# A change to a kernel

A Trainium2 kernel in Tile. Each change is traced through the code before it is run; then its result is given, and at the end why.

## The inputs

From the reference program:

~~~python
D_MODEL = 1024
BATCH = 1
SEQ = 1024
DEPTH = 2
N_MEM = 256
D_MAIN = D_MODEL
N_POOL_GROUPS = 4
POOL_WINDOWS = (2, 4, 8, 16)
POOL_GROUP = D_MAIN // N_POOL_GROUPS
FOX_HEADS = 16
FOX_HEAD_DIM = D_MAIN // FOX_HEADS
MEM_HEADS = 4
MEM_HEAD_DIM = 128
D_MEM = MEM_HEADS * MEM_HEAD_DIM
D_MIX = D_MAIN + D_MEM
D_IN = 2 * D_MIX
N_A = DEPTH // 2
N_B = DEPTH - N_A
Q_BLOCK = 128
ALPHA = (2 * DEPTH) ** 0.25
BETA = (8 * DEPTH) ** -0.25
LN_EPS = 1e-5
DEPTH_2 = 1
MIX_WIDTH = D_MODEL
GMLP_WIDTH = MIX_WIDTH // 2
RWKV_WIDTH = MIX_WIDTH - GMLP_WIDTH
HEAD_DIM = 64
GMLP_HEADS = GMLP_WIDTH // HEAD_DIM
RWKV_HEADS = RWKV_WIDTH // HEAD_DIM
CHUNK = 128
DECAY_LORA = 32
ICLR_LORA = 32
GATE_LORA = 96
RWKV_PROJ = 3 * RWKV_WIDTH + DECAY_LORA + ICLR_LORA + GATE_LORA
IN_WIDTH = 2 * GMLP_WIDTH + RWKV_PROJ
N_GROUPS = 4
EXPERTS_PER_GROUP = 8
N_EXPERTS = N_GROUPS * EXPERTS_PER_GROUP
TOP_K = 2
EXPERT_HIDDEN = 512
MOE_BLOCK = 128
RMS_EPS = 1e-6
GN_EPS = 64e-5
def setup_inputs(seed=0):
    out = dict(first_inputs(seed))
    for name, value in second_inputs(seed + 1).items():
        if name != "x":
            out[name + "_2"] = value
    return out
def setup_inputs(seed=0):
    import zlib
    import numpy as np
    out = dict(_drawn_inputs(seed))
    spreads = {}
    factors = {'mem': 2.888,
     'w_mem_kv': 2.747,
     'pool_scale': 3.359,
     'ada_b_2': 4.137,
     'norm1_g_2': 3.245,
     'gmlp_ln_w_2': 8.0,
     'gmlp_ln_b_2': 8.0,
     'gmlp_bs_2': 3.234,
     'rwkv_w2_2': 8.0,
     'rwkv_k_k_2': 21.809,
     'rwkv_k_a_2': 4.827,
     'rwkv_gn_w_2': 8.0,
     'rwkv_gn_b_2': 39.903,
     'norm2_g_2': 3.248,
     'router_group_b_2': 8.0,
     'router_expert_b_2': 25.15}
    for name, (base, spread) in spreads.items():
        noise = np.random.default_rng([zlib.crc32(name.encode()), seed]).standard_normal(out[name].shape)
        drawn = base * np.exp(spread * noise) if base else spread * noise
        out[name] = __import__('jax').numpy.asarray(drawn.astype(out[name].dtype))
    for name, factor in factors.items():
        out[name] = (out[name] * factor).astype(out[name].dtype)
    return out
~~~

## The kernel

This version passes the check below. Parts that the changes do not touch are left out, as marked.

~~~python
from contextlib import ExitStack
import numpy as np
import concourse.bass as bass
import concourse.tile as tile
from concourse import mybir
F32 = mybir.dt.float32
F32R = mybir.dt.float32r
BF16 = mybir.dt.bfloat16
I32 = mybir.dt.int32
AF = mybir.ActivationFunctionType
ALU = mybir.AluOpType
AX = mybir.AxisListType
PSUM = bass.MemoryType.PSUM
DRAM = bass.MemoryType.DRAM
S = 1024
D = 1024
NT = S // 128
KD = D // 128
ALPHA = 4.0 ** 0.25
# ... lines 20 to 23 left out
FOX_H = 16
# ... lines 25 to 27 left out
class Prog:
# ... lines 29 to 33 left out
        self.items = []
# ... lines 35 to 39 left out
    def pool(self, name, bufs=1, space=None, right=False):
        st = ExitStack()
        kw = {"reuse_waits": "tile", "side": "right" if right else "left"} if space is None else {"space": space}
# ... lines 43 to 45 left out
    def store(self, dst, src):
        self.later.append((self.item + self.lag, dst, src))
    def flush(self, upto=None):
        while self.later and (upto is None or self.later[0][0] <= upto):
            _, dst, src = self.later.pop(0)
            self.nc.sync.dma_start(dst, src)
# ... lines 52 to 55 left out
    def add(self, fn, *specs):
        self.items.append((fn, specs))
    def fence(self, n=0):
        self.items.append((None, n))
    def emit(self):
        specs, fences = [], []
        for fn, ss in self.items:
            if fn is None:
                fences.append(len(specs))
# ... lines 65 to 67 left out
        fences.append(n)
# ... lines 69 to 78 left out
        def split_one():
# ... lines 80 to 82 left out
            ap, cols, eng, *scale = specs[split]
            r = raws.pop(split)[:, :cols]
            if scale:
                row = scale[0]()
                rv = r.rearrange("p (k n) -> p k n", n=512)
                self.nc.gpsimd.tensor_tensor(rv, rv, row.unsqueeze(1).to_broadcast([128, cols // 512, 512]), ALU.mult)
            h = self.hl.tile([128, 1024], F32R, name="wh", tag="wh")[:, :cols]
            l = self.hl.tile([128, 1024], F32R, name="wl", tag="wl")[:, :cols]
            p = ap.shape[0]
            self.nc.scalar.copy(h[:p], r[:p])
# ... lines 93 to 96 left out
        for fn, ss in self.items:
# ... lines 98 to 117 left out
        self.items = []
    def mm3(self, ps, ah, al, bh, bl, start, stop):
        mm = self.nc.tensor.matmul
        mm(ps, ah, bh, start=start, stop=False)
        mm(ps, ah, bl, start=False, stop=False)
        mm(ps, al, bh, start=False, stop=stop)
    def split(self, h, l, src, eng="v"):
        self.nc.scalar.copy(h, src)
        e = self.nc.gpsimd if eng == "g" else self.nc.vector
        e.tensor_tensor(l, src, h.bitcast(F32), ALU.subtract)
    def bank(self):
        return self.ps1.tile([128, 512], F32, name="mm", tag="mm")
    def banks2(self):
        return self.ps2.tile([128, 1024], F32, name="at", tag="at")
    def weave(self, dense, side, per=1):
        k = 0
        for d, (fn, specs) in enumerate(dense):
            self.add(fn, *specs)
            c = 0
            while k < len(side) and side[k][0] <= d and c < per:
                self.add(side[k][1])
                k += 1
                c += 1
        for s in side[k:]:
            self.add(s[1])
    def setup(self):
# ... lines 144 to 153 left out
        self.small = self.pool("small", 4)
# ... lines 155 to 157 left out
        self.ident = c.tile([128, 128], F32, name="ident")
# ... lines 159 to 161 left out
        nc.gpsimd.affine_select(self.ident, ones, pattern=[[1, 128]], base=0, channel_multiplier=-1,
# ... lines 163 to 165 left out
        self.dram = self.pool("dram", 1, DRAM)
        self.x1d = self.dram.tile([S, D], F32, name="x1d")
        self.x2d = self.dram.tile([S, D], F32, name="x2d")
# ... lines 169 to 173 left out
    def load_xt(self, src, j):
        if j < KD:
            h, q = divmod(j, 4)
            t = self.ld.tile([128, 1024], F32, name="ld", tag="ld", bufs=6)
            self.lds[j] = tv = t.rearrange("p (k n) -> p k n", k=2)
            self.nc.sync.dma_start(tv, src[:, 2 * q:2 * q + 2, h * 512:(h + 1) * 512])
    def split_xt(self, j):
        h, q = divmod(j, 4)
        self.split(self.xh[h][:, 2 * q:2 * q + 2], self.xl[h][:, 2 * q:2 * q + 2], self.lds.pop(j))
    def proj(self, spec, evac, M=128):
        hold = {}
        def half(h):
            wh, wl = hold["w"]
            ps = self.bank()[:M]
            for k in range(KD):
                self.mm3(ps, wh[:, k], wl[:, k], self.xh[h][:, k], self.xl[h][:, k], k == 0, k == KD - 1)
            evac(h, ps)
        def first(w):
            hold["w"] = [t.rearrange("p (k n) -> p k n", k=KD) for t in w]
            half(0)
        return [(first, [spec]), (lambda: half(1), [])]
    def mem_kv(self, first, between):
        nc = self.nc
        self.kvd = self.dram.tile([128, 4, 1024], F32, name="kvd")
# ... lines 198 to 210 left out
        def mk(l, h, wt):
            wh, wl = [t.rearrange("p (k n) -> p k n", k=KD) for t in wt]
            ps = self.bank()[:, :NM]
            for k in range(KD):
                self.mm3(ps, wh[:, k], wl[:, k], self.memh[:, k], self.meml[:, k], k == 0, k == KD - 1)
            s = slice(h * NM, (h + 1) * NM)
            self.split(w[l][:, 0, s], w[l][:, 1, s], ps)
        hold = {}
        def mv(l, c, wt):
            wh, wl = [t.rearrange("p (k n) -> p k n", k=2) for t in wt]
            if c == 0:
                hold["ps"] = [self.bank() for _ in range(2)]
            for m in range(2):
                for j in range(2):
                    k = 2 * c + j
                    s = slice(m * 128, (m + 1) * 128)
                    self.mm3(hold["ps"][m], self.memh[:, k, s], self.meml[:, k, s], wh[:, j], wl[:, j],
                             k == 0, k == KD - 1)
            if c == 3:
                for m in range(2):
                    s = slice(m * 512, (m + 1) * 512)
                    self.split(w[l][:, 2, s], w[l][:, 3, s], hold["ps"][m])
# ... lines 233 to 236 left out
        for l in range(2):
            for c in range(8):
# ... lines 239 to 242 left out
                if n == 0:
                    self.add(first)
# ... lines 245 to 254 left out
    def mem_attention(self, l):
        nc = self.nc
        scale = 128.0 ** -0.5
        q, sg, P, PT = {}, {}, {}, {}
# ... lines 259 to 269 left out
        def logits(u):
# ... lines 271 to 273 left out
            for t in range(4):
                s = slice(t * 128, (t + 1) * 128)
                self.mm3(ps[:, t], qh[:, s], ql[:, s], self.mkh[:, hd], self.mkl[:, hd], True, True)
            st = self.small.tile([128, 16], F32, name="mst", tag="mst")
            nc.vector.reduce_max(st[:, 0:4], ps, axis=AX.X)
            nc.vector.tensor_scalar(st[:, 4:8], st[:, 0:4], -scale, None, ALU.mult)
            p = self.mp.tile([128, 4, NM], F32, name="P", tag="P", bufs=2)
            for t in range(4):
                nc.scalar.activation(p[:, t], ps[:, t], AF.Exp, bias=st[:, 4 + t:5 + t], scale=scale,
                                     accum_out=st[:, 8 + t:9 + t])
            nc.vector.reciprocal(st[:, 12:16], st[:, 8:12])
            for t in range(4):
                nc.vector.tensor_scalar(p[:, t], p[:, t], st[:, 12 + t:13 + t], None, ALU.mult)
            P[u] = p
        def turn(u):
            p = P.pop(u)
            ps = self.banks2().rearrange("p (m s) -> p m s", m=2)
            for m in range(2):
                for t in range(4):
                    nc.tensor.transpose(ps[:, m, t * 128:(t + 1) * 128], p[:, t, m * 128:(m + 1) * 128], self.ident)
# ... lines 294 to 296 left out
            PT[u] = (th, tl)
        def values(u):
            hd, h = u
            th, tl = PT.pop(u)
            ps = self.bank()
            for m in range(2):
                s = slice(hd * 128, (hd + 1) * 128)
                self.mm3(ps, self.mvh[:, m, s], self.mvl[:, m, s], th[:, m], tl[:, m], m == 0, m == 1)
            if h == 0:
                if hd == 0:
                    self.ymem = []
                self.ymem.append(self.y_tile())
            self.y_out(self.mp, self.ymem[hd], h, ps, 0.5, sg.pop(u))
        dense = []
        for hd in range(MEM_H):
            dense += self.proj((self.i["w_in"][l, 8 + hd], 1024, "g"), q_evac(hd))
            dense += self.proj((self.i["w_in"][l, 20 + hd], 1024, "g"), g_evac(hd))
        units = [(hd, h) for hd in range(MEM_H) for h in range(2)]
        side = []
        for n in range(len(units) + 2):
            fs = []
            if n < len(units):
                fs.append(lambda u=units[n]: logits(u))
            if 0 <= n - 1 < len(units):
                fs.append(lambda u=units[n - 1]: turn(u))
            if 0 <= n - 2 < len(units):
                fs.append(lambda u=units[n - 2]: values(u))
            hd, h = units[min(n, len(units) - 1)]
            side.append((4 * hd + 2 * h + 1, lambda fs=fs: [f() for f in fs]))
        dense[1:3] = dense[2:0:-1]
        return dense, side
    def silu2(self, pool, ps, bufs):
        nc = self.nc
        sg = pool.tile([128, 512], F32, name="sg", tag="sg", bufs=bufs)
        nc.scalar.activation(sg, ps, AF.Tanh, scale=0.5)
        nc.vector.scalar_tensor_tensor(sg, sg, 1.0, ps, op0=ALU.add, op1=ALU.mult)
        return sg
    def y_tile(self):
        return (self.yp.tile([128, 1024], F32R, name="yh", tag="yh"),
                self.yp.tile([128, 1024], F32R, name="yl", tag="yl"))
    def y_out(self, pool, y, h, ps, scale, sg):
        t = pool.tile([128, 512], F32, name="y32", tag="y32", bufs=1)
        self.nc.vector.scalar_tensor_tensor(t, ps, scale, sg, op0=ALU.mult, op1=ALU.mult)
        c = slice(h * 512, (h + 1) * 512)
        self.split(y[0][:, c], y[1][:, c], t, "g")
    def out_group(self, wname, l, g, ys, first, last=None, row=None):
        nc = self.nc
        hold = {}
        def quantum(i, half):
            ps = self.bank()
            for k in range(4):
                wh, wl = hold[half][k // 2]
                yh, yl = ys()[k]
                s = slice(i * 128, (i + 1) * 128)
                self.mm3(ps, yh[:, s], yl[:, s], wh[:, k % 2], wl[:, k % 2], k == 0, k == 3)
            r = self.r[i][:, half * 512:(half + 1) * 512]
            if first:
                nc.vector.scalar_tensor_tensor(r, r, ALPHA, ps, op0=ALU.mult, op1=ALU.add)
            else:
                nc.vector.tensor_tensor(r, ps, r, ALU.add)
            if last is not None and half == 1:
                last(i)
        def start(i, half, w0, w1):
            hold[half] = [[t.rearrange("p (k n) -> p k n", k=2) for t in w] for w in (w0, w1)]
            quantum(i, half)
        def item(i, half):
            if i:
                return (lambda: quantum(i, half), [])
            ap = self.i[wname][l, g, half] if l is not None else self.i[wname][g, half]
            ex = [] if row is None else [lambda: row()[:, half * 512:(half + 1) * 512]]
            return (lambda w0, w1: start(i, half, w0, w1), [(ap[0], 1024, "g", *ex), (ap[1], 1024, "g", *ex)])
        if last is None:
            return [item(i, half) for half in range(2) for i in range(NT)]
        order = [(i + j, half) for i in (0, 6) for half in range(2) for j in range(2)]
        order[4:4] = [(i, half) for i in range(2, 6) for half in range(2)]
        return [item(i, half) for i, half in order]
    def out_rows(self, items, fs, more=()):
        done = [2, 3] + [2 * i + 1 for i in range(2, 6)] + [14, 15]
        todo = [(done[i] + lag, i, lambda i=i, f=f: f(i), ()) for lag, f in fs for i in range(NT)]
        todo += [(n - 0.5, 0, it[0], it[1]) for n, it in enumerate(items)]
        todo += [(len(items) + 1.2 + 2 * n, 0, it[0], it[1]) for n, it in enumerate(more)]
        for n, _, f, specs in sorted(todo, key=lambda t: t[:2]):
            if n == len(items) - 2.5:
                self.add(f, *specs)
                self.fence(2)
            else:
                self.add(f, *specs)
    def cumsum(self, out, x, keep, tot):
        V = self.nc.vector
        runs = lambda t: t.rearrange("p (a b) -> p a b", b=32)
        V.memset(keep, 1.0)
        V.memset(runs(keep)[:, :, 0:1], 0.0)
        V.tensor_tensor_scan(out, keep, x, 0.0, op0=ALU.mult, op1=ALU.add)
        V.memset(tot, 0.0)
        V.tensor_tensor_scan(tot[:, 1:], runs(keep)[:, :, 1], runs(out)[:, :, 31], 0.0, op0=ALU.mult, op1=ALU.add)
        V.tensor_tensor(runs(out), runs(out), tot[:, :32].unsqueeze(2).to_broadcast([tot.shape[0], 32, 32]), ALU.add)
    def row(self, pool, src, name):
        t = pool.tile([128, src.shape[-1]], F32, name=name)
        self.nc.sync.dma_start(t, bass.AP(tensor=src.tensor, offset=src.offset, ap=[[0, 128], [1, src.shape[-1]]]))
# ... lines 396 to 398 left out
    def layer_norm(self, i):
        nc = self.nc
        r = self.r[i]
        st = self.small.tile([128, 18], F32, name="lst", tag="lst")
# ... lines 403 to 410 left out
    def norm_unit(self, i):
        r, st = self.r[i], self.lst[i]
        self.nc.scalar.activation(r, r, AF.Identity, bias=st[:, 17:18], scale=st[:, 15:16])
# ... lines 414 to 417 left out
    def turn_rows(self, i, src):
        nc = self.nc
        h, o = divmod(i, 4)
        s = slice(o * 128, (o + 1) * 128)
        ps = self.banks2().rearrange("p (k t) -> p k t", k=KD)
        for k in range(KD):
            nc.tensor.transpose(ps[:, k], src[:, k * 128:(k + 1) * 128], self.ident)
        self.split(self.xh[h][:, :, s], self.xl[h][:, :, s], ps)
    def layer0(self):
# ... lines 427 to 460 left out
        ymem = lambda: self.ymem
        U, PM, SG = {}, {}, {}
        self.ymain = {}
        def u_evac(g, j):
            w = W[g]
            def f(h, ps):
# ... lines 467 to 472 left out
                nc.scalar.copy(u[:, 16:], ps)
# ... lines 474 to 496 left out
        def mix(g, w):
            wh, wl = [t.rearrange("p (k n) -> p k n", k=2) for t in w]
            for j in range(2):
                self.ymain[2 * g + j] = self.y_tile()
            for h in range(2):
                for j in range(2):
                    y = self.ymain[2 * g + j]
                    ph, pl = PM[g, h]
                    ps = self.bank()
                    s = slice(j * 128, (j + 1) * 128)
                    for k in range(2):
                        self.mm3(ps, wh[:, k, s], wl[:, k, s], ph[:, k], pl[:, k], k == 0, k == 1)
                    c = 2 * g + j
                    self.y_out(self.pg, y, h, ps, self.psc[:, c:c + 1], SG.pop((g, j, h)))
        def ug(g):
            it = []
            for j in range(2):
                it += self.proj((self.i["w_in"][0, 2 * g + j], 1024, "g"), u_evac(g, j))
            for j in range(2):
                it += self.proj((self.i["w_in"][0, 12 + 2 * g + j], 1024, "g"), g_evac(g, j))
            return it
# ... lines 518 to 520 left out
        L = u[0] + self.out_group("w_out", 0, 0, ymem, True) + [mixitem(0)] + u[1] + [mixitem(1)] + u[2][:2]
        L += self.out_group("w_out", 0, 1, lambda: [self.ymain[k] for k in range(4)], False)
        L += u[2][2:] + [mixitem(2)] + u[3] + [mixitem(3)]
        for it in L:
            self.add(it[0], *it[1])
# ... lines 526 to 533 left out
        d, self.side = self.mem_attention(1)
        self.first, self.rest = d[:2], d[2:]
        def scale(i):
            self.norm_scale(i)
            self.store(self.x1d[i * 128:(i + 1) * 128], self.r[i])
        og = self.out_group("w_out", 0, 2, lambda: [self.ymain[k] for k in range(4, 8)], False, self.layer_norm)
        self.out_rows(og, [(1, self.norm_unit), (2, scale), (5, lambda i: self.turn_rows(i, self.r[i]))], self.first)
        self.add(lambda: self.close("ln", "r"))
    def layer1_proj(self):
        nc = self.nc
        dt = self.dram.tile
        self.qd = dt([8, 2, 128, S], F32, name="qd")
        self.kd = dt([8, 2, 128, S], F32, name="kd")
        self.vd = dt([NT, 128, FOX_H, 128], F32, name="vd")
        self.gd = dt([8, 128, S], F32, name="gd")
        self.ncd = dt([FOX_H, S], F32, name="ncd")
# ... lines 550 to 554 left out
        self.weave(self.rest, [(k - 2, f) for k, f in self.side])
# ... lines 556 to 559 left out
        hold = {}
        def qk_evac(dst, p, scale):
            def f(h, ps):
                if h == 0:
                    hold["t"] = [self.st.tile([128, S], F32R, name=f"qk{a}", tag=f"qk{a}", bufs=2) for a in "hl"]
                th, tl = hold["t"]
                c = slice(h * 512, (h + 1) * 512)
                nc.scalar.activation(th[:, c], ps, AF.Copy, scale=scale)
                nc.vector.scalar_tensor_tensor(tl[:, c], ps, scale, th[:, c].bitcast(F32), op0=ALU.mult, op1=ALU.subtract)
# ... lines 569 to 577 left out
        def f_evac(h, ps):
            st = self.st
            if h == 0:
                self.fb = st.tile([16, 1], F32, name="fb")
                nc.sync.dma_start(self.fb, self.i["b_forget"])
                hold["f"] = st.tile([16, S], F32, name="fe")
                hold["c"] = [st.tile([16, S], F32, name=f"c{a}") for a in range(2)]
            nc.scalar.activation(hold["c"][0][:, h * 512:h * 512 + 512], ps, AF.Identity, bias=self.fb)
        def f_tail():
            x, m, e = hold["c"] + [hold["f"]]
            nc.vector.tensor_scalar(m, x, 0.0, None, ALU.min)
            nc.vector.scalar_tensor_tensor(e, m, 2.0, x, op0=ALU.mult, op1=ALU.subtract)
            nc.scalar.activation(e, e, AF.Exp)
            nc.scalar.activation(e, e, AF.Ln, bias=1.0)
        def f_scan():
            x, m, e = hold["c"] + [hold["f"]]
# ... lines 594 to 597 left out
        def v_group(g):
            hold = {}
            def quantum(i):
                h, o = divmod(i, 4)
                s = slice(o * 128, (o + 1) * 128)
                ps = self.bank()[:, :256]
                for k in range(KD):
                    wh, wl = hold["w"][k // 4]
                    self.mm3(ps, self.xh[h][:, k, s], self.xl[h][:, k, s], wh[:, k % 4], wl[:, k % 4],
                             k == 0, k == KD - 1)
                v = self.st.tile([128, 4, 2, 64], F32R, name="vst", tag="vst", bufs=3)
                self.split(v[:, :, 0], v[:, :, 1], ps.rearrange("p (a b) -> p a b", a=4))
                self.store(self.vd[i][:, 4 * g:4 * g + 4], v.rearrange("p a b c -> p a (b c)").bitcast(F32))
            def start(w0, w1):
                hold["w"] = [[t.rearrange("p (k n) -> p k n", k=4) for t in w] for w in (w0, w1)]
                quantum(0)
            it = [(start, [(self.i["w_v"][g, c], 1024, "g") for c in range(2)])]
            return it + [(lambda i=i: quantum(i), []) for i in range(1, NT)]
        dense = self.proj((self.i["w_f"], KD * 16, "g"), f_evac, M=16)
        for p in range(8):
            dense += self.proj((self.i["w_in"][1, p], 1024, "g"), qk_evac(self.qd, p, -0.125))
        for p in range(8):
            dense += self.proj((self.i["w_k"][p], 1024, "g"), qk_evac(self.kd, p, 1.0))
        for g in range(4):
            dense += v_group(g)
        for p in range(8):
            dense += self.proj((self.i["w_in"][1, 12 + p], 1024, "g"), g_evac(p))
        ad = {}
        def mod_load(m):
            if m < 48:
                n, j = divmod(m, 4)
                ad[m] = t = self.st.tile([128, 2, 512], F32, name="ad", tag="ad", bufs=3)
                nc.sync.dma_start(t, self.i["ada_w"][n, j].rearrange("p (k n) -> p k n", k=2))
        def mod_unit(n, j):
# ... lines 632 to 640 left out
            n, j = divmod(m, 4)
            t = ad.pop(m)
            if j == 0:
                hold["mb", n] = b = st.tile([1, 512], F32, name="mb", tag="mb", bufs=3)
                nc.sync.dma_start(b, self.i["ada_b"][:, n * 512:(n + 1) * 512])
            for a in range(2):
                k = 2 * j + a
                s = self.cc[:, k:k + 1]
                if k == 0:
                    hold["acc"] = st.tile([128, 512], F32, name="acc", tag="acc", bufs=2)
                    nc.vector.tensor_scalar(hold["acc"], t[:, a], s, None, ALU.mult)
                else:
                    nc.vector.scalar_tensor_tensor(hold["acc"], t[:, a], s, hold["acc"], op0=ALU.mult, op1=ALU.add)
            mod_load(m + 3)
            if j == 3:
                hold["accs"] = hold.get("accs", []) + [(n, hold["acc"])]
        def mod_sum():
            n, acc = hold["accs"].pop(0)
            ps = self.bank()[:1]
            nc.tensor.matmul(ps, self.ones[:, 0:1], acc, start=True, stop=True)
            b = hold["mb", n]
            nc.vector.tensor_tensor(b, ps, b, ALU.add)
            self.store(self.modd[:, n * 512:(n + 1) * 512], b)
        side = [(2, f_tail), (5, f_scan)]
        for m in range(49):
            side.append((4 + m, lambda m=m: mod_unit(*divmod(m, 4))))
            if m and m % 4 == 0:
                side.append((6 + m, mod_sum))
        side.sort(key=lambda t: t[0])
        self.weave(dense, side, 2)
        self.add(lambda: self.close("st", "xt"))
# ... lines 672 to 678 stand in the diff
            self.r = [rp.tile([128, D], F32, name=f"r{i}") for i in range(NT)]
            self.fx = self.pool("fx")
            ib = self.fx.tile([128, 128], BF16, name="identb")
            nc.vector.tensor_copy(ib, self.ident)
            mb = self.fx.tile([128, 128], BF16, name="maskb")
            zero = self.fx.tile([128, 128], BF16, name="zerob")
            nc.vector.memset(zero, 0.0)
            nc.gpsimd.affine_select(mb, zero, pattern=[[-1, 128]], base=0, channel_multiplier=1,
                                    compare_op=ALU.is_ge, fill=MASKED)
            self.identb, self.maskb = ib, mb
        def load_r():
            for i in range(NT):
                nc.sync.dma_start(self.r[i], self.x1d[i * 128:(i + 1) * 128])
        def load_head(hd):
            p, e = divmod(hd, 2)
            s = slice(64 * e, 64 * e + 64)
            fx = self.fx
            A[hd] = a = fx.tile([128, S], F32R, name="qa", tag="qa", bufs=2)
            B[hd] = b = fx.tile([128, S], F32R, name="kb", tag="kb", bufs=2)
            C[hd] = c = fx.tile([64, S], F32R, name="kc", tag="kc", bufs=2)
            V[hd] = v = fx.tile([128, NT, 128], F32R, name="vv", tag="vv", bufs=2)
            nc.sync.dma_start(a[0:64].bitcast(F32), self.qd[p, 0, s])
            nc.sync.dma_start(a[64:128].bitcast(F32), self.qd[p, 1, s])
            nc.sync.dma_start(b[0:64].bitcast(F32), self.kd[p, 0, s])
            nc.sync.dma_start(b[64:128].bitcast(F32), self.kd[p, 0, s])
            nc.sync.dma_start(c.bitcast(F32), self.kd[p, 1, s])
            nc.sync.dma_start(v.bitcast(F32), self.vd[:, :, hd].rearrange("i p c -> p i c"))
            NCB[hd] = n = fx.tile([128, S], F32, name="ncb", tag="ncb", bufs=2)
# ... lines 707 to 713 stand in the diff
            ps = self.banks2()
            n = (i + 1) * 128
            qs = slice(i * 128, n)
            a, b, c = A[hd], B[hd], C[hd]
            for n0 in range(0, n, 512):
                n1 = min(n, n0 + 512)
                nc.tensor.matmul(ps[:, n0:n1], a[:, qs], b[:, n0:n1], start=True, stop=False)
                if n1 == n:
                    nc.tensor.matmul(ps[:, n - 128:n], self.identb, self.maskb, start=False, stop=False,
                                     skip_group_check=True)
                nc.tensor.matmul(ps[:, n0:n1], a[0:64, qs], c[:, n0:n1], start=False, stop=True)
            L[u] = ps
        def soft(u):
# ... lines 727 to 747 stand in the diff
            if i % 2 == 0:
                t = {}
                for a in "hl":
                    t[a, 0] = self.fx.tile([128, 4, 256], F32R, name=f"pt{a}0", tag=f"pt{a}0", bufs=2)
                    if i >= 4:
                        t[a, 1] = self.fx.tile([128, 4, 256], F32R, name=f"pt{a}1", tag=f"pt{a}1", bufs=1)
                PT[hd, i // 2] = t
            t = PT[hd, i // 2]
            c = slice((i % 2) * 128, (i % 2) * 128 + 128)
            T[u] = []
            for q in range(2):
                k0, k1 = 4 * q, min(4 * q + 4, i + 1)
                if k1 > k0:
                    T[u].append((t["h", q][:, :k1 - k0, c], t["l", q][:, :k1 - k0, c], ps[:, k0:k1]))
            for h, l, src in T[u]:
                nc.scalar.copy(h, src)
        def turn_l(u):
            for h, l, src in T.pop(u):
                nc.vector.tensor_tensor(l, src, h.bitcast(F32), ALU.subtract)
        def values(hd, b):
            p, e = divmod(hd, 2)
            t = PT.pop((hd, b))
            ps = self.bank()[:, :256]
# ... lines 771 to 777 left out
            if b == 0 and e == 0:
                O[p] = self.fx.tile([128, S], F32, name="oo", tag="oo", bufs=2)
            x = self.fx.tile([64, 256], F32, name="ox", tag="ox", bufs=2)
            X[hd, b] = (ps, x)
        def values_x(hd, b):
            ps, x = X[hd, b]
            nc.scalar.copy(x, ps[64:128])
        def values_o(hd, b):
            p, e = divmod(hd, 2)
            ps, x = X.pop((hd, b))
            nc.vector.tensor_tensor(O[p][64 * e:64 * e + 64, b * 256:b * 256 + 256], ps[0:64], x, ALU.add)
            if b == 3 and e == 1:
                y = self.ymain[p] = self.y_tile()
                o, g = O.pop(p), G.pop(p)
                nc.vector.scalar_tensor_tensor(o, o, 0.5, g, op0=ALU.mult, op1=ALU.mult)
                self.split(y[0], y[1], o, "g")
        self.add(begin)
        self.add(lambda: load_head(0))
        self.add(load_r)
        units = [(hd, i) for hd in range(FOX_H) for i in range(NT)]
        side = []
# ... lines 799 to 815 stand in the diff
            if pv:
                values(pv[0], pv[1] // 2)
            if old:
# ... lines 819 to 832 stand in the diff
                self.add(it[0], *it[1])
        def end_fox():
            self.close("fx")
            self.ln = ln = self.pool("ln", right=True)
            self.gt = self.row(ln, self.i["ln_g"][1], "gt")
            self.bt = self.row(ln, self.i["ln_b"][1], "bt")
            self.g1 = self.row(ln, self.i["norm1_g"], "g1")
            sc = self.row(ln, self.modd[:, D:2 * D], "sc")
            self.b1 = self.row(ln, self.modd[:, 0:D], "b1")
            nc.vector.scalar_tensor_tensor(self.g1, sc, 1.0, self.g1, op0=ALU.add, op1=ALU.mult)
            self.open_xt()
        self.add(end_fox)
        Hn, S2 = {}, {}
        def scale(i):
            self.norm_scale(i)
            self.store(self.x2d[i * 128:(i + 1) * 128], self.r[i])
            Hn[i] = h = self.ln.tile([128, D], F32, name="hn", tag="hn", bufs=3)
            S2[i] = self.rms(h, self.r[i])
        def modulate(i):
            h = Hn[i]
            nc.vector.scalar_tensor_tensor(h, self.r[i], S2[i], self.g1, op0=ALU.mult, op1=ALU.mult)
            nc.gpsimd.tensor_tensor(h, h, self.b1, ALU.add)
        og = self.out_group("w_out", 1, 2, lambda: [self.ymain[k] for k in range(4, 8)], False, self.layer_norm)
        self.out_rows(og, [(1, self.norm_unit), (2, scale), (4, modulate), (6, lambda i: self.turn_rows(i, Hn[i]))])
        self.add(lambda: self.close("ln", "r", "y"))
    def rms(self, tmp, x):
        nc = self.nc
        st = self.small.tile([128, 4], F32, name="rst", tag="rst")
        nc.scalar.activation(tmp, x, AF.Square, accum_out=st[:, 0:1])
# ... lines 862 to 864 left out
    def proj_rows(self, spec, evac):
        hold = {}
        def quantum(i):
            h, o = divmod(i, 4)
            s = slice(o * 128, (o + 1) * 128)
            ps = self.bank()[:, :256]
            for k in range(KD):
                wh, wl = hold["w"][k // 4]
                self.mm3(ps, self.xh[h][:, k, s], self.xl[h][:, k, s], wh[:, k % 4], wl[:, k % 4],
                         k == 0, k == KD - 1)
            evac(i, ps)
        def start(w0, w1):
            hold["w"] = [[t.rearrange("p (k n) -> p k n", k=4) for t in w] for w in (w0, w1)]
            quantum(0)
        it = [(start, [(spec[c], 1024, "g") for c in range(2)])]
        return it + [(lambda i=i: quantum(i), []) for i in range(1, NT)]
    def col(self, pool, name, n=4):
        src = self.i[name]
        t = pool.tile([src.shape[0], src.shape[1]], F32, name=name)
        self.nc.sync.dma_start(t, src)
        return t
    def rwkv_front(self):
        nc = self.nc
        V, G, A = nc.vector, nc.gpsimd, nc.scalar
        dt = self.dram.tile
        sp = {n: dt([8, 128, 4, 128], F32, name=n + "d") for n in ("at", "bt", "kt", "rt", "vt")}
        sp.update({n: dt([4, 128, S], F32, name=n + "d") for n in ("bon", "gate", "E", "k")})
# ... lines 892 to 894 left out
        Z, O = {}, {}
        w = {}
        def begin():
# ... lines 898 to 908 left out
            for e in range(2):
                q = slice(64 * e, 64 * e + 64)
                G.affine_select(lo[q], self.ones[q, 0:64], pattern=[[1, 64]], base=0, channel_multiplier=-1,
                                compare_op=ALU.is_gt, fill=0.0)
                G.affine_select(inc[q], self.ones[q, 0:64], pattern=[[1, 64]], base=0, channel_multiplier=-1,
# ... lines 914 to 929 left out
            G.memset(w["keep"], 1.0)
            G.memset(w["keep"][:, :, 0:1], 0.0)
            w["z1"] = [rw.tile([64, S], F32R, name="z1" + a) for a in "hl"]
            ca = rw.tile([128, 14], F32, name="ca")
            w["ca"] = [ca[:, k:k + 1] for k in range(14)]
        def shift(h, ps, dst, mu, omu, ca):
            c = slice(h * 512, (h + 1) * 512)
            A.activation(dst[:, c], ps, AF.Identity, scale=omu)
# ... lines 938 to 943 left out
        def t4(n, bufs=1):
            return self.rw.tile([128, S], F32, name=n, tag=n, bufs=bufs)
# ... lines 946 to 964 left out
        def l2_evac(h, ps):
            if h == 0:
                w["t2"] = t4("z", 3)
                w["z2"] = [self.rw.tile([96, S], F32R, name="z2" + a, tag=n) for a, n in (("h", "kk"), ("l", "keep"))]
            shift(h, ps, w["t2"][:96], w["mu2"], w["omu2"], w["ca"][13][:96])
            if h == 1:
                t = w["t2"][:96]
                A.activation(t, t, AF.Tanh, scale=0.5)
                V.tensor_scalar(t, t, 0.5, 0.5, ALU.mult, ALU.add)
                self.split(w["z2"][0], w["z2"][1], t)
        def lora(wt, zt, rows, p):
            ps = self.banks2()
            m = slice(p * 128, (p + 1) * 128)
            for h in range(2):
                c = slice(h * 512, (h + 1) * 512)
                self.mm3(ps[:, c], wt[0][rows, m], wt[1][rows, m], zt[0][rows, c], zt[1][rows, c], True, True)
# ... lines 981 to 988 left out
        def blocks(src):
            ps = self.banks2()
            for h in range(2):
                c = slice(h * 512, (h + 1) * 512)
                nc.tensor.matmul(ps[:, c], self.one, src[:, c], start=True, stop=True)
            return ps
        def s_decay(p):
            if p == 0:
                w["E"] = self.iv.tile([128, 2, S], F32, name="E2", tag="LT")
            t = t4("T", 3)
            A.activation(t, lora(w["wa"], w["z1"], slice(0, 32), p), AF.Tanh, bias=w["w0"][:, p:p + 1], scale=0.5)
            a = O["A", p] = self.iv.tile([128, S], F32, name="A", tag="prod", bufs=2)
            A.activation(a, lora(w["wa"], w["z1"], slice(32, 64), p), AF.Tanh, bias=w["a0"][:, p:p + 1], scale=0.5)
# ... lines 1002 to 1005 left out
        def s_square(p):
            sq = O["sq", p] = t4("T", 3)
            A.activation(sq, Z["k", p], AF.Square, scale=w["k_k"][:, p:p + 1])
        def s_norm(p):
            n = O["n", p] = t4("T", 3)
            V.tensor_scalar(n, blocks(O.pop(("sq", p))), 1e-24, None, ALU.max)
        def s_exp(p):
            e = w["E"][:, p % 2]
            ei = O["Ei", p] = t4("Ei", 2)
            A.activation(ei, e, AF.Exp, scale=-1.0)
            A.activation(e, e, AF.Exp)
            n = O["n", p]
            A.activation(n, n, AF.Ln)
            A.activation(n, n, AF.Exp, scale=-0.5)
            V.tensor_copy(self.wC[:, p], chan(e)[:, :, 63])
            out("E", p, e)
        def s_keys(p):
            k, a, e, ei = Z.pop(("k", p)), O.pop(("A", p)), chan(w["E"][:, p % 2]), O.pop(("Ei", p))
            kk = t4("kk")
            V.scalar_tensor_tensor(kk, k, w["k_k"][:, p:p + 1], O.pop(("n", p)), op0=ALU.mult, op1=ALU.mult)
            f = t4("T", 3)
            V.tensor_scalar(f, a, w["k_a"][:, p:p + 1], w["ok_a"][:, p:p + 1], ALU.mult, ALU.add)
            G.tensor_tensor(k, k, f, ALU.mult)
            out("k", p, k)
            at = O["at"] = ot()
            V.scalar_tensor_tensor(chan(at)[:, :, 1:], chan(kk)[:, :, 1:], -1.0, e[:, :, :63], op0=ALU.mult, op1=ALU.mult)
            V.tensor_scalar(chan(at)[:, :, 0:1], chan(kk)[:, :, 0:1], -1.0, None, ALU.mult)
            bt = O["bt"] = ot()
# ... lines 1034 to 1036 left out
            G.tensor_tensor(kt, k, ei, ALU.mult)
# ... lines 1038 to 1040 left out
        def s_gram(p):
            at, bt = O["at"], O["bt"]
# ... lines 1043 to 1048 left out
            V.tensor_tensor(chan(l), ps, self.mlo[:, None, :].to_broadcast([128, 16, 64]), ALU.mult)
            for e in range(2):
                nc.sync.dma_start(self.Ld[p, e].rearrange("c s t -> s c t"), chan(l)[64 * e:64 * e + 64])
        def s_gate(p):
            o = ot()
            A.copy(o, lora(w["g2"], w["z2"], slice(0, 96), p))
            out("gate", p, o)
        def s_load(p):
            O["e"], O["k"] = t4("Ei", 2), t4("Ei", 2)
            nc.sync.dma_start(O["e"], sp["E"][p])
            nc.sync.dma_start(O["k"], sp["k"][p])
        def s_read(p):
            r = Z["r", p]
            pr = O["pr"] = t4("T", 3)
            V.scalar_tensor_tensor(pr, r, w["r_k"][:, p:p + 1], O["k"], op0=ALU.mult, op1=ALU.mult)
            V.tensor_tensor(r, r, O["e"], ALU.mult)
            out("rt", p, r)
        def s_bonus(p):
# ... lines 1067 to 1069 left out
            V.tensor_tensor(o, blocks(O["pr"]), v, ALU.mult)
            out("bon", p, o)
        self.add(begin)
        dense = self.proj((self.i["w_l1"], KD * 64, "g"), l1_evac, M=64)
        zd = lambda n, p: self.proj((self.i["w_z"][4 * "rkv".index(n) + p], 1024, "g"), z_evac(n, p))
        for p in range(4):
            dense += zd("k", p)
        for p in range(4):
            dense += zd("v", p) + zd("r", p)
            if p == 0:
                dense += self.proj((self.i["w_l2"], KD * 96, "g"), l2_evac, M=96)
        side = []
        for p in range(4):
            d = 2 + 2 * p
            for k, f in ((0, s_decay), (1, s_square), (2, s_norm), (2, s_exp), (3, s_keys), (4, s_gram)):
                side.append((d + k, lambda f=f, p=p: f(p)))
            d = 10 + 4 * p + 2 * (p > 0)
            for k, f in ((0 if p else 2, s_load), (3, s_read), (5 if p < 3 else 3, s_bonus)):
                side.append((d + k, lambda f=f, p=p: f(p)))
            side.append((17 + 3 * p, lambda p=p: s_gate(p)))
        return dense, side
    def rwkv_inverse(self):
        nc = self.nc
        V = nc.vector
        dt = self.dram.tile
# ... lines 1095 to 1097 left out
        def begin():
            iv = self.iv
            w["L"] = iv.tile([128, 2, 32, 32], F32, name="LT", tag="LT")
            w["T"] = iv.tile([128, 2, 32, 32], F32, name="TT")
            for b in range(2):
                s = slice(32 * b, 32 * b + 32)
                nc.sync.dma_start(w["L"][:, b], self.Ld[:, :, :, s, s].rearrange("p e c s t -> (p e c) s t"))
# ... lines 1105 to 1107 left out
        def step(t, b):
            T, L = w["T"][:, b], w["L"][:, b]
            pr = self.iv.tile([128, 1024], F32, name="prod", tag="prod", bufs=2)[:, :t * t]
            pr = pr.rearrange("p (c s) -> p c s", c=t)
            lcol = bass.AP(tensor=L.tensor, offset=L.offset + t, ap=[L.ap[0], [0, t], [32, t]])
            V.tensor_tensor(pr, T[:, :t, :t], lcol, ALU.mult)
            V.tensor_reduce(T[:, :t, t], pr, axis=AX.X, op=ALU.add)
        def end():
# ... lines 1116 to 1122 left out
            V.tensor_copy(w["L"][:, 0].rearrange("p t c -> p t c"), w["T"][:, 0].rearrange("p c t -> p t c"))
            nc.sync.dma_start(self.Tnd.rearrange("p e c s t -> (p e c) s t"), w["L"][:, 0])
        return [begin] + [lambda t=t, b=b: step(t, b) for t in range(1, 32) for b in range(2)] + [end]
    def gmlp_proj(self):
# ... lines 1127 to 1137 left out
        it = []
        for n in "vu":
            for g in range(2):
                it += self.proj_rows(self.i["w_z" + n][g], evac(n, g))
        return begin, it
    def gmlp_mix(self):
        nc = self.nc
        w = {}
        def begin():
            self.ya = [self.xt.tile([128, 4, S], F32R, name="ya" + a, tag=f"xh{k}") for k, a in enumerate("hl")]
            w["v"] = [self.xt.tile([128, NT, 512], F32R, name="gv" + a, tag=f"xl{k}") for k, a in enumerate("hl")]
        def cut(i):
            self.split(w["v"][0][:, i], w["v"][1][:, i], self.gv[:, i], "vg"[i % 2])
        def setup():
# ... lines 1152 to 1154 left out
            ws = g.tile([128, 8, 128], F32, name="ws")
            nc.sync.dma_start(ws, self.i["ws"])
            nc.gpsimd.affine_select(ws, ws, pattern=[[0, 8], [1, 128]], base=0, channel_multiplier=-1,
# ... lines 1158 to 1161 left out
        def norm(i):
            v = self.gv[:, i]
            st = self.small.tile([128, 12], F32, name="gst", tag="gst")
            nc.vector.bn_stats(st[:, 0:6], v)
            nc.vector.bn_aggr(st[:, 6:8], st[:, 0:6])
            nc.vector.tensor_scalar(st[:, 8:9], st[:, 7:8], LN_EPS, None, ALU.add)
            self.rsqrt(st[:, 9:10], st[:, 8:9], None)
            nc.vector.scalar_tensor_tensor(v, v, st[:, 6:7], w["lw"], op0=ALU.subtract, op1=ALU.mult)
            nc.vector.scalar_tensor_tensor(v, v, st[:, 9:10], w["lb"], op0=ALU.mult, op1=ALU.add)
# ... lines 1171 to 1186 left out
    def rwkv_merge(self):
        nc = self.nc
        PE = nc.tensor
# ... lines 1190 to 1195 left out
        def tile(n):
            return self.mg.tile([128, 16, 32], F32, name=n, tag=n, bufs=2)
# ... lines 1198 to 1213 left out
        def first(p):
# ... lines 1215 to 1230 left out
    def rwkv_chain(self):
        nc = self.nc
        V, G, PE, A = nc.vector, nc.gpsimd, nc.tensor, nc.scalar
# ... lines 1234 to 1247 left out
        def load(g):
# ... lines 1249 to 1259 left out
            for o in range(2):
                c = 2 * g + o
                M = w["M", c] = cw.tile([128, 8, 2, 64], F32, name="M4", tag="M4", bufs=4)
                for e in range(2):
                    nc.sync.dma_start(M[HI, e::2, 0], sp["at"][g, 64 * e:64 * e + 64, :, 64 * o:64 * o + 64])
                T = w["T", c] = cw.tile([64, 8, 64], F32, name="T2", tag="T2", bufs=4)
# ... lines 1266 to 1305 left out
            t = w["X"] = self.cw.tile([64, 8, 64], F32, name="X", tag="X", bufs=1)
# ... lines 1307 to 1311 left out
        def c2(c):
            ps = self.bank()[HI].rearrange("t (h v) -> t h v", h=8)
            T, X, vu = w.pop(("T", c)), w["X"], w["VU", c]
# ... lines 1315 to 1352 left out
    def rwkv_out(self):
        nc = self.nc
        V, G = nc.vector, nc.gpsimd
# ... lines 1356 to 1389 left out
    def block2(self):
        nc = self.nc
        dense, side = self.rwkv_front()
# ... lines 1393 to 1398 left out
        A = self.add
        nf = len(dense)
        dense = dense + gp
# ... lines 1402 to 1427 left out
        side = [x for _, x in sorted(enumerate(side), key=lambda t: (t[1][0], t[0]))]
# ... lines 1429 to 1453 left out
    def block2_out(self):
        nc = self.nc
        V, G, PE = nc.vector, nc.gpsimd, nc.tensor
# ... lines 1457 to 1475 left out
        def scale(i):
# ... lines 1477 to 1497 left out
        for it in self.out_group("w_out2", None, 0, ya, False, row=gate):
            self.add(it[0], *it[1])
        for _ in range(self.raw2_bufs):
# ... lines 1501 to 1529 left out
        h = pool.tile([128, 1024], F32R, name="wh", tag="wh")
        l = pool.tile([128, 1024], F32R, name="wl", tag="wl")
# ... lines 1532 to 1534 left out
    def route(self):
        nc = self.nc
        V, G, PE, A = nc.vector, nc.gpsimd, nc.tensor, nc.scalar
# ... lines 1538 to 1544 left out
        G.iota(iota, pattern=[[1, 128]], base=0, channel_multiplier=0, allow_small_or_imprecise_dtypes=True)
# ... lines 1546 to 1554 left out
        def T(shape, name, dt=F32):
# ... lines 1556 to 1559 left out
        G.affine_select(up, one, pattern=[[1, 128]], base=0, channel_multiplier=-1, compare_op=ALU.is_gt, fill=0.0)
# ... lines 1561 to 1563 left out
        G.iota(tok, pattern=[[S, 2], [128, NT]], base=1, channel_multiplier=1, allow_small_or_imprecise_dtypes=True)
# ... lines 1565 to 1589 left out
        O = []
# ... lines 1591 to 1673 left out
    def extra_slots(self):
        V, PE = self.nc.vector, self.nc.tensor
# ... lines 1676 to 1699 left out
        ps = self.banks2().rearrange("p (k t) -> p k t", k=KD)
# ... lines 1701 to 1713 left out
        self.nc.scalar.activation(sg, ps, AF.Tanh, scale=0.5)
        self.nc.vector.scalar_tensor_tensor(sg, sg, 1.0, ps, op0=ALU.add, op1=ALU.mult)
        return sg
    def a_up(self, sg, ps):
        self.nc.vector.scalar_tensor_tensor(sg, sg, 0.5, ps, op0=ALU.mult, op1=ALU.mult)
    def a_turn(self, a):
        ps = self.bank().rearrange("p (k t) -> p k t", k=4)
# ... lines 1721 to 1732 left out
        self.nc.vector.scalar_tensor_tensor(y, ps, wt, self.g2row, op0=ALU.mult, op1=ALU.mult)
        return y
    def experts(self):
        nc = self.nc
        X, PG, PU, PD, SG, AT, Y = {}, {}, {}, {}, {}, {}, {}
# ... lines 1738 to 1742 left out
        for _ in range(self.hl_bufs):
            self.moe_split()
        X[0] = self.x_turn(self.xg[0])
# ... lines 1746 to 1785 left out
    def overflow(self):
        nc = self.nc
        V, PE = nc.vector, nc.tensor
# ... lines 1789 to 1822 left out
    def final(self):
        nc = self.nc
        V, G = nc.vector, nc.gpsimd
# ... lines 1826 to 1828 left out
        ys = [[f.tile([128, D], F32, name=f"fy{k}{i}") for k in range(2)] for i in range(NT)]
# ... lines 1830 to 1832 left out
        st = f.tile([128, NT, 4], F32, name="fst")
# ... lines 1834 to 1855 left out
def chunks(w, n):
    K, N = w.shape
    return np.ascontiguousarray(w.reshape(K // 128, 128, N // n, n).transpose(2, 1, 0, 3)).reshape(N // n, 128, -1)
def rows512(w, per):
    K, N = w.shape
# ... lines 1861 to 1941 left out
~~~

## The check

Each version is built for the chip and then run in the instruction-level simulator with its race detector on. The run must end, and the outputs must be finite and agree with the reference within bounds. A version can fail by a data race, a semaphore race, a deadlock, NaN or inf, wrong values, a read of memory that it has not written, or a refusal by the build. The simulator fills memory that was never written with NaN and refuses most reads of bytes that still belong to an earlier tile. Tile gives a tile its slot at its first write; tiles of one tag take their slots in the order in which the code first writes them, while other ready work may be reordered; a deadlock over slots is found when the kernel is built.

## Change 1, to the kernel above

~~~diff
--- before.py
+++ after.py
@@ -672,7 +672,8 @@
     def layer1_fox(self):
         nc = self.nc
         A, B, C, V, NCB, G = {}, {}, {}, {}, {}, {}
-        P, PT, O, L, T, X = {}, {}, {}, {}, {}, {}
+        P, PT, O, L, T, X, SUM = {}, {}, {}, {}, {}, {}, {}
+        rsd = self.dram.tile([FOX_H, 8, 128], F32, name="rsd")
         self.ymain = {}
         def begin():
             rp = self.pool("r", right=True)
@@ -707,7 +708,7 @@
             src = self.ncd[hd:hd + 1]
             nc.sync.dma_start(n, bass.AP(tensor=src.tensor, offset=src.offset, ap=[[0, 128], [1, S]]))
             if e == 0:
-                G[p] = g = fx.tile([128, S], F32, name="gg", tag="gg", bufs=1)
+                G[p] = g = fx.tile([128, S], F32, name="gg", tag="gg", bufs=2)
                 nc.sync.dma_start(g, self.gd[p])
         def qk(u):
             hd, i = u
@@ -727,21 +728,33 @@
             hd, i = u
             n = (i + 1) * 128
             ps = L.pop(u)
-            st = self.small.tile([128, 4], F32, name="fst", tag="fst")
-            p = self.fx.tile([128, S], F32, name="pp", tag="pp", bufs=4)
+            if i == 0:
+                SUM[hd] = self.small.tile([128, 16], F32, name="fst", tag="fst")
+            st = SUM[hd]
+            p = P[u] = self.fx.tile([128, S], F32, name="pp", tag="pp", bufs=3)
             nc.vector.tensor_tensor_reduce(out=p[:, :n], in0=ps[:, :n], in1=NCB[hd][:, :n], scale=1.0, scalar=3e38,
-                                           op0=ALU.add, op1=ALU.min, accum_out=st[:, 0:1])
-            nc.scalar.activation(p[:, :n], p[:, :n], AF.Exp, bias=st[:, 0:1], scale=-1.0, accum_out=st[:, 2:3])
-            P[u] = p, st
-        def norm(u):
-            hd, i = u
-            n = (i + 1) * 128
-            p, st = P[u]
-            nc.vector.reciprocal(st[:, 3:4], st[:, 2:3])
-            nc.gpsimd.tensor_tensor(p[:, :n], p[:, :n], st[:, 3:4].to_broadcast([128, n]), ALU.mult)
+                                           op0=ALU.add, op1=ALU.min, accum_out=st[:, i:i + 1])
+            nc.scalar.activation(p[:, :n], p[:, :n], AF.Exp, bias=st[:, i:i + 1], scale=-1.0,
+                                 accum_out=st[:, 8 + i:9 + i])
+        def sums(hd):
+            st = SUM.pop(hd)
+            p, e = divmod(hd, 2)
+            nc.vector.reciprocal(st[:, 0:8], st[:, 8:16])
+            ps = self.bank()[0:8, 0:128]
+            nc.tensor.transpose(ps, st[:, 0:8], self.ident)
+            t = self.small.tile([8, 128], F32, name="rs8", tag="rs8", bufs=2)
+            nc.scalar.copy(t, ps)
+            nc.sync.dma_start(rsd[hd], t)
+            if e == 0:
+                G["s", p] = self.fx.tile([128, S], F32, name="rs", tag="rs")
+            src = rsd[hd]
+            nc.sync.dma_start(G["s", p][64 * e:64 * e + 64],
+                              bass.AP(tensor=src.tensor, offset=src.offset, ap=[[0, 64], [1, S]]))
+            if e == 1:
+                nc.gpsimd.tensor_tensor(G[p], G[p], G.pop(("s", p)), ALU.mult)
         def turn(u):
             hd, i = u
-            p, _ = P.pop(u)
+            p = P.pop(u)
             ps = self.banks2().rearrange("p (k t) -> p k t", t=128)
             for k in range(i + 1):
                 nc.tensor.transpose(ps[:, k], p[:, k * 128:(k + 1) * 128], self.ident)
@@ -799,17 +812,15 @@
         N = len(units)
         def step(n):
             u = lambda k: units[n - k] if 0 <= n - k < N else None
-            new, old = u(0), u(3)
-            pv = u(4) if u(4) and u(4)[1] % 2 else None
-            px = u(5) if u(5) and u(5)[1] % 2 else None
+            new, old = u(0), u(2)
+            pv = u(3) if u(3) and u(3)[1] % 2 else None
+            px = u(4) if u(4) and u(4)[1] % 2 else None
             if new and new[1] == 0 and new[0] + 1 < FOX_H:
                 load_head(new[0] + 1)
             if old:
                 turn(old)
             if px:
                 values_x(px[0], px[1] // 2)
-            if u(1):
-                norm(u(1))
             if new:
                 qk(new)
                 soft(new)
@@ -819,14 +830,16 @@
                 turn_l(old)
             if px:
                 values_o(px[0], px[1] // 2)
-        side = [lambda n=n: step(n) for n in range(N + 5)]
+            if old and old[1] == 7:
+                sums(old[0])
+        side = [lambda n=n: step(n) for n in range(N + 4)]
         mem = self.out_group("w_out", 1, 0, lambda: self.ymem, True)
         g0 = self.out_group("w_out", 1, 1, lambda: [self.ymain[k] for k in range(4)], False)
         dense = {}
         for j, it in enumerate(mem):
-            dense.setdefault(4 + j, []).append(it)
+            dense.setdefault(6 + 4 * j, []).append(it)
         for j, it in enumerate(g0):
-            dense.setdefault(68 + j, []).append(it)
+            dense.setdefault(71 + 4 * j, []).append(it)
         for n, f in enumerate(side):
             self.add(f)
             for it in dense.get(n, []):
~~~

### Trace

1. The diff by hunk.
 - Maps and DRAM: `SUM` is added, and `rsd` is a DRAM tile [16, 8, 128].
 - `gg` goes from bufs 1 to 2.
 - `soft`: `fst` becomes [128, 16], one per head. `pp` goes from 4 to 3. The minimum goes to column i and the sum to column 8+i.
 - `norm` is removed. `sums` is added: reciprocal, PE transpose into an `mm` bank, `rs8`, `rsd`, a broadcast load into `rs`, and a GpSimd multiply into `G[p]`.
 - `step`: the turn lag goes 3 to 2, values 4 to 3, `px` 5 to 4, and N+5 steps become N+4.
 - Dense items: `mem` moves from 4+j to 6+4j, and `g0` from 68+j to 71+4j.

2. Is the algebra right? P is now exp(min-x), unnormalised, at most 1 and with a row sum of at least 1. The output has head dims on partitions and queries on columns, so the divisor depends on head half and column. `rs` rows 64e..64e+63 hold the reciprocal of the divisor over S, and `G[p]` is multiplied by it before `values_o` forms o*0.5*g. The result is equal up to rounding.

3. Are all 16 columns of `fst` written before use? For hd=0, i=0..7 write columns 0..7 and 8..15 at steps 0..7. `sums(0)` runs when `old` is (0,7), at step 9. The reciprocal overwrites columns 0..7, the biases already read by the Exps; Tile orders that WAR. Head 1 allocates its own `fst` at step 8, and the pool has 4 buffers. Closed.

4. Is the transpose legal? `st[:, 0:8]` is [128, 8], the identity is [128, 128], and the output is 8 partitions by 128 fp32 in one bank. ScalarE evacuates it, so no DMA or GpSimd touches PSUM. Row i holds queries of tile i, so `rsd[hd]` read as `[1, S]` runs in token order. Each half of `rs` is filled by its own head: steps 9 and 17 for p=0. GpSimd reads both only after step 17's load. The DRAM write and read go through one tile, with the same hand-built access pattern form as the `ncd` load.

5. Does `G[p]` get its factor in time? For p=0, `sums(1)` is at step 17, and `values_o(1,3)` at 8+7+4=19. For p=7, `sums(15)` is at 129 and `values_o` at 131. `rs` has one slot, next written at step 25. `gg` for p=2 loads at step 24, after `G[0]` is nominally used at 19. The order is right.

6. `pp` with 3 slots: step n turns n-2 and then writes n, so two or three are live. `pt*0` and `pt*1` keep the relative order of turn and values, because both lags fell by one. Last step: units 127 + 4 = 131, so N+4 = 132 steps cover it, and the last `g0` item is at 71+60=131. All items are emitted.

7. Who holds the y slots while the dense items are spread? Every `mem` item reads all four `ymem` pairs through `ys()[k]`. Old items ran at 4..19, and the old `ymain[0]` was written at 8+7+5=20. Old `g0` ran 68..83, with `ymain[3]` at 68 and `ymain[4]` at 84. New `mem` runs 6..66, while `ymain[0]` is written at 19, `ymain[1]` at 35, `ymain[2]` at 51 and `ymain[3]` at 67. New `g0` runs 71..131 while `ymain[4..7]` come at 83, 99, 115 and 131. The new schedule wants eight live pairs; the old one needed four.

8. The opening of `yp` is left out. Can it hold eight? Old bytes per partition in this phase:
 - `qa`, `kb`, `kc`, `vv`, `ncb`: 5 x 8192 = 40960
 - `gg` 4096, `pp` 16384, `pt*0` 16384, `pt*1` 8192, `oo` 8192, `ox` 2048
 - three bf16 tiles 768
 - `r` 8 x 4096 = 32768

 The sum is 129792. Eight y pairs are 8 x 8192 = 65536, giving 195328. An out group holds two weight pairs at once, at least 16384 more in `hl`, giving 211712, and one raw tile of 4096 gives 215808. The Trainium skill (SBUF) puts usable space at about 208 KiB = 212992. So the passing kernel cannot have had eight pairs. The old step numbers meet exactly at four, and layer 0's order (`out_group` before `mix(0)`, the second group before `mix(2)`) fits four as well. The exact count stays unprinted.

9. With four pairs, does the late release merely delay work? The first write of `ymain[0]`, `self.split(y[0], y[1], o, "g")` at step 19, takes the slot of `ymem[0]`. That slot is released only after the `mem` item at step 66. Until then `O[0]` stays live, because the split reads it. `oo` has 2 slots: O[0] and O[1]. `O[2]` is first written by `values_o(4,0)` at 32+1+4=37 and cannot get a slot.

10. Can the `mem` items still run to 66 past that block? `values(4,0)` took an `mm` bank at step 36, released only by the blocked `values_o`. Later values at 38, 40, 42, 44 and 46 take further `mm` banks, each also waiting on `O[2]`. PSUM has 8 banks and each `at` tile takes two, so `mm` has at most six. All are held by step 46, and earlier with fewer. The `mem` items at 50..66 call `self.bank()` on that tag after those tiles and cannot start.

11. Could reordering free it? Tiles of one tag are first written in code order, so a dense item cannot take its bank ahead of the values tiles. The cycle is: `ymain[0]` slot -> `mem` item 66 -> `mm` bank -> `values_o(4,*)` -> `oo` slot -> split of `ymain[0]`. With five pairs the same happens one step on: `ymain[1]` blocks, `O[3]` blocks at 53, and the `mm` banks at 52, 54, 56, 58 fill before 66 if there are at most four or so. With six or seven the pressure is milder.

12. Space: `gg` +4096, `pp` -4096, `rs` +4096, plus about 1.2 KiB in `small`. The remaining pools are unprinted, so the total cannot be formed; a refusal for space is possible but not shown.

13. Weighing: arithmetic, columns, transpose and the DRAM round trip hold. The spread dense items stretch the life of `ymem` across three later y writes, and eight pairs are excluded by bytes. The most likely first failure is the slot cycle found when the kernel is built; a space refusal comes second.

Verdict before the run: it deadlocks (chance of passing: 9 in 100).

### Result

The version deadlocked.

~~~text
DeadlockException: Deadlock detected!
Tile qa_8437 (needed by I-8441, InstDMACopy from kernel.py::701) is waiting for a slot of tag 'qa' (without tag= or offset=, a tile's tag is its name) of pool 'fx' (bufs=2); all of that tag's slots are held by qa_7931, qa_8182.
Tile yh_8321 (needed by I-8324, InstTensorCopy from kernel.py::125) is waiting for a slot of tag 'yh' (without tag= or offset=, a tile's tag is its name) of pool 'y' (bufs=4); all of that tag's slots are held by yh_4227, yh_4455, yh_4683, yh_4821.
If the tiles on a line above must be live at the same time, raise bufs= for their tag or give some of them another tag.
  line 1951, in kernel: with tile.TileContext(nc) as tc:
~~~

## Trying a fix

Steps 7 to 9 found it: `yh_8321`, from `self.split` in `values_o`, is `ymain[0]` at step 19, and the four `yh` holders are `ymem`, kept until step 66. `bufs=4` confirms step 8. The fix lets both dense groups finish before the next y write.

~~~diff
--- before.py
+++ after.py
@@ -838,7 +838,7 @@
         dense = {}
         for j, it in enumerate(mem):
-            dense.setdefault(6 + 4 * j, []).append(it)
+            dense.setdefault(3 + j, []).append(it)
         for j, it in enumerate(g0):
-            dense.setdefault(71 + 4 * j, []).append(it)
+            dense.setdefault(67 + j, []).append(it)
         for n, f in enumerate(side):
             self.add(f)
~~~

The 16 `mem` items run at 3..18, before `ymain[0]` at 19. The `g0` items run at 67..82, after `ymain[3]` in step 67 and before `ymain[4]` at 83. Four pairs then suffice, and the deferred normalisation stays. The spacing is lost, since with every item reading all four pairs it wants eight live pairs. Remaining risks are the 4096 bytes of `rs`, about 1.2 KiB more in `small`, and a fault in `sums` that the deadlock hid. Chance of passing: 82 in 100.

The patched version passed the check.

The patched version passed (it was not run on a chip). It cures the slot cycle and keeps `sums`; its two changed lines were not tested singly. The message shows the fault for the `mem` line only; for the `g0` line it is inferred from step 7's count. The wide spread of the dense items is given up.

"Steps 7 to 9 found it" is too wide: step 9's `oo` part is not in the message.

## Why change 1 failed

The rule, from the setup and the message: a tile gets its slot at its first write, and a tag has only its count of slots, so a reader that runs late delays the next writer. The delay becomes a deadlock when that reader in turn waits for work that the waiting writer holds up. The message gives the two waits but not the chain that joins them: why neither holder of `qa`, by the tile numbers heads 2 and 3, was released is not shown. Every quantum of `out_group` reads all four pairs (`yh, yl = ys()[k]`), so none is freed before the group's last item. Before the change, each group ended one step ahead of the next y write.

On a chip. The build stops while the instructions are being ordered, so no program exists and nothing reaches a chip.

The trace in hindsight. The forecast was right. Steps 7 and 8 decided it: the lifetimes are recounted correctly there, and eight pairs are excluded by bytes.

Step 9 is right about the `ymem` slot; from its `oo` sentences on, steps 9 to 11 build a cycle that the message does not report. Step 11's "`values_o(4,*)` -> `oo` slot" is false here: head 4's own `qa` tile, due at step 24, never got a slot, so step 10's "All are held by step 46" is never reached. The message names neither `oo` nor `mm`.

The pass settles step 12's space doubt: the patched version keeps `sums`, `rs` and both `gg` slots, and it was built. It also supports steps 2 to 5.

To carry over. When matmul items are spread over more steps, list for each tile they read its last reader's step against the first-write steps of the next tiles of that tag, and compare the peak with `bufs`. Where the peak is larger, ask whether the last reader can still run while the next writer waits.
